# A change to a kernel

A Trainium2 kernel in Tile for eight cores. Each change is traced through the code before it is run; then its result is given, and at the end why.

## The inputs

From the reference program:

~~~python
D_MODEL = 1024
BATCH = 1
SEQ = 256
DEPTH = 1
POOL_WIDTH = 512
POOL_WINDOWS = (2, 4, 8, 16)
POOL_GROUPS = len(POOL_WINDOWS)
POOL_GROUP_WIDTH = POOL_WIDTH // POOL_GROUPS
N_HEADS = 8
HEAD_DIM = 64
ATTN_WIDTH = N_HEADS * HEAD_DIM
N_IDX_HEADS = 4
IDX_DIM = 64
IDX_SCALE = (IDX_DIM ** -0.5) * (N_IDX_HEADS ** -0.5)
ATTN_SCALE = HEAD_DIM ** -0.5
TOPK_MAX = 256
Q_BLOCK = 128
REL_BUCKETS = 32
REL_MAX_DIST = 128
N_BRANCHES = 2
N_EXPERTS = 32
TOP_K_EXPERTS = 4
D_FF = D_MODEL
SWIGLU_LIMIT = 7.0
SWIGLU_ALPHA = 1.702
RMS_EPS = 1e-5
NEG_BIG = -1e30
SPLIT_SIZES = (POOL_WIDTH, ATTN_WIDTH, ATTN_WIDTH, ATTN_WIDTH,
               N_IDX_HEADS * IDX_DIM, IDX_DIM, N_IDX_HEADS, N_BRANCHES * D_MODEL)
D_IN = sum(SPLIT_SIZES)
kernel_name = "hybrid_pool_dsa_gated_moe_block"
_drawn_inputs = setup_float32
def setup_float32(seed: int = 0) -> dict:
    key = jax.random.key(0)
    ks = jax.random.split(key, 20)
    f32 = jnp.float32
    nrm = lambda k, shape, sc: jax.random.normal(k, shape, f32) * sc
    return {
        "x": nrm(ks[0], (BATCH, SEQ, D_MODEL), 1.0),
        "mix_norm": 1.0 + nrm(ks[1], (DEPTH, D_MODEL), 0.02),
        "w_in": nrm(ks[2], (DEPTH, D_MODEL, D_IN), D_MODEL ** -0.5),
        "pool_w": nrm(ks[3], (DEPTH, POOL_GROUPS, POOL_GROUP_WIDTH, POOL_GROUP_WIDTH), POOL_GROUP_WIDTH ** -0.5),
        "pool_scale": 1.0 + nrm(ks[4], (DEPTH, POOL_WIDTH), 0.1),
        "w_branch_pool": nrm(ks[5], (DEPTH, POOL_WIDTH, D_MODEL), POOL_WIDTH ** -0.5),
        "w_branch_attn": nrm(ks[6], (DEPTH, ATTN_WIDTH, D_MODEL), ATTN_WIDTH ** -0.5),
        "rel_bias": nrm(ks[7], (REL_BUCKETS, N_HEADS), 0.5),
        "w_out": nrm(ks[8], (DEPTH, D_MODEL, D_MODEL), D_MODEL ** -0.5),
        "ffn_norm": 1.0 + nrm(ks[9], (DEPTH, D_MODEL), 0.02),
        "w_router": nrm(ks[10], (DEPTH, D_MODEL, N_EXPERTS), D_MODEL ** -0.5),
        "b_router": nrm(ks[11], (DEPTH, N_EXPERTS), 0.01),
        "w1": nrm(ks[12], (DEPTH, N_EXPERTS, D_MODEL, 2 * D_FF), D_MODEL ** -0.5),
        "b1": nrm(ks[13], (DEPTH, N_EXPERTS, 2 * D_FF), 0.01),
        "w2": nrm(ks[14], (DEPTH, N_EXPERTS, D_FF, D_MODEL), D_FF ** -0.5),
        "b2": nrm(ks[15], (DEPTH, N_EXPERTS, D_MODEL), 0.01),
        "final_norm": 1.0 + nrm(ks[16], (D_MODEL,), 0.02),
    }
def setup_float32(seed=0):
    import zlib
    import numpy as np
    out = dict(_drawn_inputs(seed))
    spreads = {}
    factors = {'b1': 8.0, 'b2': 8.0, 'final_norm': 2.854}
    for name, (base, spread) in spreads.items():
        noise = np.random.default_rng([zlib.crc32(name.encode()), seed]).standard_normal(out[name].shape)
        drawn = base * np.exp(spread * noise) if base else spread * noise
        out[name] = __import__('jax').numpy.asarray(drawn.astype(out[name].dtype))
    for name, factor in factors.items():
        out[name] = (out[name] * factor).astype(out[name].dtype)
    return out
def setup_inputs():
    return {k: jnp.asarray(v).astype(jnp.bfloat16) for k, v in setup_float32(0).items()}
~~~

## The kernel

This version passes the check below.

~~~python
import math
from contextlib import ExitStack, nullcontext
import numpy as np
import concourse.bass as bass
from concourse import mybir
from concourse.kernels.custom_comms import mesh
BF = mybir.dt.bfloat16
F16 = mybir.dt.float16
F32 = mybir.dt.float32
ALU = mybir.AluOpType
ACTF = mybir.ActivationFunctionType
AX = mybir.AxisListType
ALL = ("core_a", "core_b", "hbm")
GROUPS = [list(range(8))]
NEG = -1e30
SENT = -3e38
CAP = 64
NS = 56
EPS = 1e-5
NBUF = 56
NBUF2 = 8
INFLIGHT = 4
def input_shard_spec():
    return {
        "pool_w": (None, ("core_a", "core_b"), None, "hbm"),
        "pool_scale": (None, ALL),
        "w_branch_pool": (None, None, ALL),
        "w_branch_attn": (None, None, ALL),
        "rel_bias": (None, ALL),
        "w_out": (None, ALL, None),
        "w1": (None, ALL, None, None),
        "b1": (None, ALL, None),
        "w2": (None, ALL, None, None),
        "b2": (None, ALL, None),
    }
def _bucket(n):
    n = np.maximum(n, 0)
    nf = np.maximum(n, 1).astype(np.float32)
    large = 16 + (np.log(nf / np.float32(16)) / np.float32(math.log(128 / 16)) * np.float32(16)).astype(np.int32)
    return np.where(n < 16, n, np.minimum(large, 31))
def _onehot():
    import ml_dtypes
    bf = ml_dtypes.bfloat16
    dist = 255 - np.arange(512)
    onehot = np.zeros((32, 512), np.float32)
    onehot[_bucket(dist), np.arange(512)] = 1.0
    return onehot.astype(bf)
def kernel(tc, ins, outs):
    nc = tc.nc
    out = outs[0]
    onehot_d = nc.inline_tensor(_onehot(), name="c_onehot")
    skew_d = nc.dram_tensor("skew_scratch", [1, 512], BF)
    w_in = ins["w_in"][0]
    w_in_k = w_in.rearrange("(k p) c -> p k c", p=128)
    pid = nc.sync.partition_id()
    pid_v = nc.vector.partition_id()
    pid_g = nc.gpsimd.partition_id()
    pg = pid // 2
    streams = (f"s{i}" for i in range(16))
    es = ExitStack()
    sb = es.enter_context(tc.tile_pool(name="sb", bufs=1))
    wp = es.enter_context(tc.tile_pool(name="wp", bufs=NBUF))
    mm = ExitStack()
    ea = ExitStack()
    A = ea.enter_context(tc.tile_pool(name="A", bufs=1))
    ps = mm.enter_context(tc.tile_pool(name="ps", bufs=1, space=bass.MemoryType.PSUM))
    def psum(name, tag, shape, dt=F32):
        return ps.tile(shape, dt, name=name, tag=tag)
    ld = nc.sync.dma_start
    gg = A.tile([16, 128], BF, name="gg")
    nc.scalar.dma_start(gg[0:8, :], ins["mix_norm"][0].rearrange("(k p) -> k p", p=128))
    nc.scalar.dma_start(gg[8:16, :], ins["ffn_norm"][0].rearrange("(k p) -> k p", p=128))
    xt = A.tile([128, 2, 1024], BF, name="xt")
    for t in range(2):
        ld(xt[:, t, :], ins["x"][0, t * 128 : (t + 1) * 128, :])
    widx = A.tile([128, 8, 324], BF, name="widx")
    ld(widx[:], w_in_k[:, :, 2048:2372])
    relb = A.tile([32, 1], BF, name="relb")
    ld(relb[:], ins["rel_bias"][:, :])
    oneh = A.tile([32, 512], BF, name="oneh")
    ld(oneh[:], onehot_d[:, :])
    wqkv = A.tile([128, 8, 3, 64], BF, name="wqkv")
    for j in (0, 1):
        ld(wqkv[:, :, j, :], w_in_k[:, :, bass.ds(pid * 64 + (512 + 512 * j), 64)])
    ld(wqkv[:, :, 2, :], w_in_k[:, :, bass.ds(pid * 64 + 1536, 64)])
    psc = A.tile([128, 1], BF, name="psc")
    ld(psc[0:64, :], ins["pool_scale"][0].rearrange("(p o) -> p o", o=1))
    wpool = A.tile([128, 8, 128], BF, name="wpool")
    ld(wpool[:], w_in_k[:, :, bass.ds(pg * 128, 128)])
    gq = sb.tile([4, 2, 256], BF, name="gq")
    ld(gq[:, 0, :], ins["ffn_norm"][0].rearrange("(q f) -> q f", q=4))
    ld(gq[:, 1, :], ins["final_norm"][:].rearrange("(q f) -> q f", q=4))
    wgate = A.tile([128, 8, 2, 128], BF, name="wgate")
    ld(wgate[:, :, 0, :], w_in_k[:, :, bass.ds(pid * 128 + 2372, 128)])
    poolw = A.tile([128, 64], BF, name="poolw")
    ld(poolw[:], ins["pool_w"][0, 0])
    ld(wgate[:, :, 1, :], w_in_k[:, :, bass.ds(pid * 128 + 3396, 128)])
    br = sb.tile([1, 32], BF, name="br")
    ld(br[:], ins["b_router"][0:1, :])
    wbr = sb.tile([128, 2, 4, 128], BF, name="wbr")
    ld(wbr[:, 1], ins["w_branch_pool"][0].rearrange("(q b) d -> q b d", b=4))
    ld(wbr[:, 0], ins["w_branch_attn"][0].rearrange("(q b) d -> q b d", b=4))
    wout = sb.tile([128, 1024], BF, name="wout")
    ld(wout[:], ins["w_out"][0])
    wr = sb.tile([128, 8, 32], BF, name="wr")
    ld(wr[:], ins["w_router"][0].rearrange("(k p) e -> p k e", p=128))
    bb = sb.tile([128, 2048], BF, name="bb")
    b1s, b2s = bb[0:4, :], bb[32:36, 0:1024]
    ld(b1s, ins["b1"][0])
    ld(b2s, ins["b2"][0])
    last = []
    def load_piece(n, src):
        second = NBUF <= len(last) < NBUF + NBUF2
        t = (wp2[0] if second else wp).tile([128, 1024], BF, name="wch", tag="wch2" if second else "wch")
        view = t[:] if n is None else t[:, 0 : 256 * n].rearrange("p (j d) -> p j d", j=n)
        i_ = nc.sync.dma_start(view, src)
        if len(last) >= INFLIGHT:
            tc.add_manual_dep(
                i_.ins,
                last[-INFLIGHT].ins.name,
                mybir.DependencyInfo(mybir.DependencyClass.Sync, mybir.DependencyReason.DATA),
                reason="pace",
            )
        last.append(i_)
        return view
    wp2 = []
    w1c, w2c = [], []
    def load_expert(e, up_only=None):
        if up_only is not False:
            w1c.append(
                [[load_piece(None, ins["w1"][0, e, 128 * k : 128 * k + 128, 1024 * i : 1024 * i + 1024]) for k in range(8)] for i in range(2)]
            )
        if up_only:
            return
        w2v = ins["w2"][0, e].rearrange("(h f p) d -> h p f d", h=2, p=128)
        def w2_piece(qq, h, c):
            return load_piece(4, w2v[h][:, :, 512 * c + 256 * qq : 512 * c + 256 * qq + 256])
        def w2_half(qq, h, c):
            return [load_piece(2, w2v[h][:, 2 * i : 2 * i + 2, 512 * c + 256 * qq : 512 * c + 256 * qq + 256]) for i in range(2)]
        if e < 3:
            w2c.append([[[w2_piece(qq, h, c) for c in range(2)] for h in range(2)] for qq in range(2)])
        else:
            w2c.append([[[w2_piece(0, h, c) for c in range(2)] for h in range(2)], [[[w2_piece(1, h, c)] if h + c < 2 else w2_half(1, h, c) for h in range(2)] for c in range(2)]])
    mhalf = sb.tile([128, 2], F32, name="mhalf")
    nc.gpsimd.memset(mhalf[:], -0.5)
    identf = sb.tile([128, 128], F32, name="identf")
    nc.gpsimd.memset(identf[:], 1.0)
    nc.gpsimd.affine_select(identf[:], identf[:], [[-1, 128]], ALU.is_equal, 0.0, base=0, channel_multiplier=1)
    identb = A.tile([128, 128], BF, name="identb")
    identh = sb.tile([128, 128], F16, name="identh")
    nc.vector.tensor_copy(identb[:], identf[:])
    nc.vector.tensor_copy(identh[:], identf[:])
    cneg = A.tile([128, 2, 256], F32, name="cneg")
    nc.gpsimd.memset(cneg[:], 0.0)
    for t in range(2):
        nc.gpsimd.affine_select(cneg[:, t, :], cneg[:, t, :], [[-1, 256]], ALU.is_ge, NEG, base=128 * t, channel_multiplier=1)
    onesh = sb.tile([128, 128], F16, name="onesh")
    nc.gpsimd.memset(onesh[:], 1.0)
    utri = sb.tile([128, 128], F16, name="utri")
    nc.gpsimd.affine_select(utri[:], onesh[:], [[1, 128]], ALU.is_gt, 0.0, base=0, channel_multiplier=-1)
    iota = sb.tile([128, CAP], F32, name="iota")
    nc.gpsimd.iota(iota[:], [[1, CAP]], base=0, channel_multiplier=0, allow_small_or_imprecise_dtypes=True)
    eq = sb.tile([4, 2, 4, 16], BF, name="eq")
    nc.gpsimd.memset(eq[:], 1.0)
    nc.gpsimd.affine_select(eq[:], eq[:], [[0, 2], [-1, 4], [0, 16]], ALU.is_equal, 0.0, base=0, channel_multiplier=1)
    ones1 = sb.tile([1, 32], F32, name="ones1")
    nc.gpsimd.memset(ones1[:], 1.0)
    warm = A.tile([1, 1], F32, name="warm")
    nc.scalar.activation(warm[:], mhalf[0:1, 0:1], ACTF.Exp)
    def rsqrt(dst, src):
        n, w = src.shape
        nc.gpsimd.tensor_scalar(dst[:], src[:], EPS, None, ALU.add)
        nc.gpsimd.tensor_tensor(dst[:], dst[:], mhalf[0:n, 0:w], ALU.pow)
    PE = mybir.EngineType.PE
    order = ExitStack()
    order.enter_context(tc.manual_schedule(engines={PE}))
    dummy = A.tile([128, 256], BF, name="dummy")
    nc.vector.memset(dummy[:], 0.0)
    spin = psum("spin", "bk6", [128, 256])
    def keep_busy(n, dst):
        for _ in range(n):
            nc.tensor.matmul(dst, dummy[:, 0:128], dummy[:], start=True, stop=True, skip_group_check=True)
    keep_busy(14, spin[:])
    gT_ps = psum("gT_ps", "bk2", [128, 16], BF)
    nc.tensor.transpose(gT_ps[:], gg[:], identb[0:16, 0:16])
    gT = sb.tile([128, 16], F32, name="gT")
    nc.vector.tensor_copy(gT[:], gT_ps[:])
    xhi = A.tile([128, 8, 256], F16, name="xhi")
    xlo = A.tile([128, 8, 256], F16, name="xlo")
    ss = A.tile([128, 2], F32, name="ss")
    rstd = sb.tile([128, 2], F32, name="rstd")
    xgs = []
    for t in range(2):
        pT = psum(f"pT{t}", f"bk{t}", [128, 8, 128], BF)
        for k in range(8):
            nc.tensor.transpose(pT[:, k, :], xt[:, t, 128 * k : 128 * k + 128], identb[:])
        for h in range(2):
            sl = slice(4 * h, 4 * h + 4)
            xg = A.tile([128, 4, 128], F32, name=f"xg{t}{h}")
            nc.vector.tensor_tensor(xg[:], pT[:, sl], gT[:, 4 * h : 4 * h + 4].unsqueeze(2).to_broadcast([128, 4, 128]), ALU.mult)
            nc.scalar.copy(xhi[:, sl, 128 * t : 128 * t + 128], xg[:])
            xgs.append((t, h, sl, xg))
    keep_busy(14, spin[:])
    for t, h, sl, xg in xgs:
        hi = xhi[:, sl, 128 * t : 128 * t + 128]
        lo_i = (nc.gpsimd if h else nc.vector).tensor_tensor(xlo[:, sl, 128 * t : 128 * t + 128], xg[:], hi, ALU.subtract)
    def later(i_):
        tc.add_manual_dep(i_.ins, lo_i.ins.name, mybir.DependencyInfo(mybir.DependencyClass.Sync, mybir.DependencyReason.DATA), reason="after the index")
    for t in range(2):
        junk = A.tile([128, 1024], BF, name=f"junk{t}", tag="junk")
        nc.scalar.activation(junk[:], xt[:, t, :], ACTF.Square, scale=1.0 / 32, accum_out=ss[:, t : t + 1])
    rsqrt(rstd, ss)
    def proj(pst, w, src=None, first=True, last=True):
        src = xhi if src is None else src
        for k in range(8):
            for o, w_ in zip(pst, w):
                nc.tensor.matmul(o, w_(k), src[:, k, :], start=(first and k == 0), stop=(last and k == 7), skip_group_check=True)
    qi = A.tile([128, 2, 256], F32, name="qi")
    ki = A.tile([128, 256], F32, name="ki")
    pk = psum("pk", "bk3", [128, 256])
    pq = [psum(f"pq{h}", f"bk{4 + h}", [128, 256]) for h in range(2)]
    idx = [([pk[0:64, :], pk[64:128, :]], [lambda k: widx[:, k, 256:320]] * 2)]
    for h in range(2):
        idx.append(([pq[h][:]], [lambda k, h=h: widx[:, k, 128 * h : 128 * h + 128]]))
    for pst, w in idx:
        proj(pst, w, xhi, True, False)
    rr_ps = psum("rr_ps", "bk7", [128, 512])
    nc.tensor.matmul(rr_ps[0:1, :], relb[:], oneh[:], start=True, stop=True)
    for pst, w in idx:
        proj(pst, w, xlo, False, True)
    rbc_ps = psum("rbc_ps", "bk2", [128, 256])
    for t in range(2):
        nc.tensor.matmul(rbc_ps[:, 128 * t : 128 * t + 128], rstd[:, t : t + 1].to_broadcast([128, 128]), identf[:], start=True, stop=True)
    rbc = A.tile([128, 256], F32, name="rbc")
    nc.scalar.copy(rbc[:], rbc_ps[:])
    nc.vector.tensor_tensor(ki[:], pk[:], rbc[:], ALU.mult)
    for h in range(2):
        nc.scalar.copy(qi[:, h, :], pq[h][:])
    wi = A.tile([128, 2, 4], F32, name="wi")
    pw = psum("pwi", "bk6", [128, 2, 4])
    for t in range(2):
        for i, src in enumerate((xhi, xlo)):
            for k in range(8):
                nc.tensor.matmul(pw[:, t, :], src[:, k, 128 * t : 128 * t + 128], widx[:, k, 320:324], start=(i + k == 0), stop=(i == 1 and k == 7))
    nc.vector.tensor_copy(wi[:], pw[:])
    score = []
    for t in (1, 0):
        S = 128 * (t + 1)
        banks = [psum(f"sc{t}_{j}", f"bk{(0 if t else 2) + j}", [128, 2, 256]) for j in range(2)]
        for h in range(4):
            j, i = h % 2, h // 2
            nc.tensor.matmul(
                banks[j][:, i, 0:S],
                qi[64 * j : 64 * j + 64, i, 128 * t : 128 * t + 128],
                ki[64 * j : 64 * j + 64, 0:S],
                start=True,
                stop=True,
                skip_group_check=True,
            )
        acc = cneg[:, t, 0:S]
        for h in range(4):
            j, i = h % 2, h // 2
            r = A.tile([128, 256], F32, name=f"relu{t}{h}", tag=f"relu{h}")
            nc.scalar.activation(r[:, 0:S], banks[j][:, i, 0:S], ACTF.Relu)
            a = A.tile([128, 256], F32, name=f"acc{t}{h}", tag=f"acc{t}{h % 2}")
            nc.vector.scalar_tensor_tensor(a[:, 0:S], r[:, 0:S], wi[:, t, h : h + 1], acc, ALU.mult, ALU.add)
            acc = a[:, 0:S]
        score.append((t, S, acc))
    order.close()
    rr = A.tile([1, 512], BF, name="rr")
    nc.scalar.copy(rr[:], rr_ps[0:1, :])
    nc.gpsimd.dma_start(skew_d[:], rr[:])
    hank = A.tile([128, 2, 256], BF, name="hank")
    for t in range(2):
        whole = skew_d[:]
        nc.gpsimd.dma_start(hank[:, t, :], bass.AP(tensor=whole.tensor, offset=whole.offset + 128 - 128 * t, ap=[[1, 128], [1, 256]]))
    flip = A.tile([128, 128], BF, name="flip")
    nc.gpsimd.memset(flip[:], 1.0)
    nc.gpsimd.affine_select(flip[:], flip[:], [[1, 128]], ALU.is_equal, 0.0, base=-127, channel_multiplier=1)
    qT = A.tile([64, 256], F16, name="qT")
    kT = A.tile([64, 256], F16, name="kT")
    pqk = psum("pqk", "bk4", [128, 256])
    pk2 = psum("pk2", "bk5", [128, 256])
    proj([pqk[0:64, :]], [lambda k: wqkv[:, k, 0, :]])
    proj([pk2[0:64, :]], [lambda k: wqkv[:, k, 1, :]])
    nc.vector.scalar_tensor_tensor(qT[:], pqk[0:64, :], 0.125, rbc[0:64, :], ALU.mult, ALU.mult)
    nc.vector.tensor_tensor(kT[:], pk2[0:64, :], rbc[0:64, :], ALU.mult)
    v = A.tile([128, 2, 64], F16, name="v")
    u = A.tile([128, 2, 128], F16, name="u")
    for t in range(2):
        pt = psum(f"ptok{t}", f"bk{6 + t}", [128, 192])
        for k in range(8):
            nc.tensor.matmul(pt[:, 0:64], xhi[:, k, 128 * t : 128 * t + 128], wqkv[:, k, 2, :], start=(k == 0), stop=(k == 7), skip_group_check=True)
            nc.tensor.matmul(pt[:, 64:192], xhi[:, k, 128 * t : 128 * t + 128], wpool[:, k, :], start=False, stop=(k == 7), skip_group_check=True)
        nc.scalar.mul(v[:, t, :], pt[:, 0:64], rstd[:, t : t + 1])
        nc.scalar.mul(u[:, t, :], pt[:, 64:192], rstd[:, t : t + 1])
    sg = sb.tile([128, 2, 256], F32, name="sg")
    for b in range(2):
        p = psum(f"pg{b}", f"bk{6 + b}", [128, 256])
        proj([p[:]], [lambda k, b=b: wgate[:, k, b, :]])
        zg = A.tile([128, 256], F32, name=f"zg{b}")
        nc.vector.tensor_tensor(zg[:], p[:], rbc[:], ALU.mult)
        nc.scalar.activation(sg[:, b, :], zg[:], ACTF.Tanh, scale=0.5)
        nc.gpsimd.tensor_scalar(sg[:, b, :], sg[:, b, :], 0.5, 0.5, ALU.mult, ALU.add)
    b1_ps = psum("b1_ps", "bk4", [128, 16, 4], BF)
    for ff in range(16):
        nc.tensor.transpose(b1_ps[:, ff, :], b1s[:, 128 * ff : 128 * ff + 128], identb[0:4, 0:4])
    b1T = sb.tile([128, 16, 4], F32, name="b1T")
    nc.scalar.copy(b1T[:], b1_ps[:])
    own = A.tile([128, 2, 2, 16], BF, name="own")
    eq16 = sb.tile([128, 16], F32, name="eq16")
    nc.vector.reduce_sum(eq16[:], identf[:].rearrange("p (b j) -> p j b", j=16), axis=mybir.AxisListType.X)
    fold = sb.tile([128, 2, 2, 16], F16, name="fold")
    later(nc.gpsimd.memset(own[:], 0.0))
    later(nc.gpsimd.memset(fold[:], 0.0))
    for j in range(2):
        nc.gpsimd.tensor_copy(own[:, j, j, :], identf[:, bass.ds(pid_g * 16, 16)])
        nc.gpsimd.tensor_copy(fold[:, j, j, :], eq16[:])
    wtab = A.tile([128, 2, 4], F32, name="wtab")
    for i in range(4):
        later(nc.gpsimd.memset(wtab[:, 0, i : i + 1], float(2 << i)))
        later(nc.gpsimd.memset(wtab[:, 1, i : i + 1], 1.0 / (2 << i)))
    wv, wi_ = (wtab[:, i, bass.ds(pid_g // 2, 1)] for i in range(2))
    band = A.tile([128, 256], F32, name="band")
    later(nc.gpsimd.iota(band[:], [[1, 256]], base=0, channel_multiplier=-1, allow_small_or_imprecise_dtypes=True))
    nc.gpsimd.tensor_scalar(band[:], band[:], wv, wi_, ALU.is_lt, ALU.mult)
    nc.gpsimd.affine_select(band[:], band[:], [[1, 256]], ALU.is_ge, 0.0, base=0, channel_multiplier=-1)
    first = A.tile([128, 16], F32, name="first")
    later(nc.gpsimd.iota(first[:], [[1, 16]], base=1, channel_multiplier=0, allow_small_or_imprecise_dtypes=True))
    nc.vector.reciprocal(first[:], first[:])
    nc.gpsimd.tensor_scalar(first[:], first[:], wi_, wv, ALU.max, ALU.mult)
    nc.gpsimd.tensor_tensor(first[:], first[:], band[:, 0:16], ALU.mult)
    apool = A.tile([128, 3, 128], F16, name="apool")
    nc.gpsimd.tensor_tensor(apool[:, 2, :], band[:, 0:128], identf[:], ALU.subtract)
    nc.gpsimd.tensor_copy(apool[:, 1, :], band[:, 128:256])
    nc.gpsimd.tensor_copy(apool[:, 0, 16:128], apool[:, 2, 16:128])
    nc.gpsimd.tensor_tensor(apool[:, 0, 0:16], first[:], identf[:, 0:16], ALU.subtract)
    mine_p = sb.tile([64, 256], F16, name="mine_p")
    mine_a = sb.tile([64, 256], F16, name="mine_a")
    pp = psum("pp", "bk5", [128, 256])
    nc.tensor.matmul(pp[:], u[:, 0, :], apool[:, 0:2, :].rearrange("p a t -> p (a t)"), start=True, stop=False, skip_group_check=True)
    nc.tensor.matmul(pp[:, 128:256], u[:, 1, :], apool[:, 2, :], start=False, stop=True, skip_group_check=True)
    pooled = A.tile([128, 256], F16, name="pooled")
    nc.scalar.copy(pooled[:], pp[:])
    pm = psum("pm", "bk6", [128, 256])
    nc.tensor.matmul(pm[0:64, :], poolw[:], pooled[:], start=True, stop=True)
    pscf = A.tile([128, 1], F32, name="pscf")
    nc.gpsimd.tensor_copy(pscf[0:64, :], psc[0:64, :])
    nc.scalar.mul(mine_p[:], pm[0:64, :], pscf[0:64, 0:1])
    every = sb.tile([128, 2, 4, 256], F16, name="every")
    def exchange_channels(i, mine):
        mesh.tile_mesh_allgather_device(
            tc, every[:, i], mine[:], "R (a b) f -> S (R a) b f", sizes={"a": 16, "b": 4}, replica_groups=GROUPS, stream=next(streams)
        )
    exchange_channels(1, mine_p)
    ownv = own[:].rearrange("p j i m -> p j (i m)")
    foldv = fold[:].rearrange("p j i m -> p j (i m)")
    def fold_rows(pz, land, extra):
        for j in range(2):
            for t in range(2):
                for q2 in range(2):
                    m = 2 * t + q2
                    q = 2 * q2 + j
                    if land is None:
                        l, rows = ownv[:, j, :], extra[:, t, 256 * q : 256 * q + 256]
                    else:
                        l, rows = foldv[:, j, :], land[:, t, 256 * q : 256 * q + 256]
                    nc.tensor.matmul(
                        pz[32 * m : 32 * m + 32, :], l, rows, start=(land is None and j == 0), stop=(j == 1), skip_group_check=True, tile_position=(0, 32 * m)
                    )
    po_ = psum("pown", "bk5", [128, 256])
    fold_rows(po_, None, xt)
    xown = sb.tile([128, 256], F32, name="xown")
    nc.scalar.copy(xown[:], po_[:])
    lgb = []
    for t, S, _ in score:
        pl = psum(f"pl{t}", f"bk{7 if t else 4}", [128, 256])
        nc.tensor.matmul(pl[:, 0:S], qT[:, 128 * t : 128 * t + 128], kT[:, 0:S], start=True, stop=False)
        nc.tensor.matmul(pl[:, 0:S], flip[:], hank[:, t, 0:S], start=False, stop=True)
        l = A.tile([128, 256], F32, name=f"lgb{t}")
        nc.vector.tensor_tensor(l[:, 0:S], pl[:, 0:S], cneg[:, t, 0:S], ALU.add)
        lgb.append(l)
    for (t, S, work), l in zip(score, lgb):
        m8 = A.tile([128, 8], F32, name=f"m8_{t}")
        for r in range(8):
            nc.vector.max(m8[:], work)
            nc.vector.match_replace(work, m8[:], work, SENT)
        l2 = A.tile([128, 256], F32, name=f"l2_{t}", tag=f"relu{2 * t}")
        nc.vector.tensor_scalar(l2[:, 0:S], work, SENT, NEG, ALU.not_equal, ALU.mult)
        m = A.tile([128, 1], F32, name=f"m_{t}")
        l3 = A.tile([128, 256], F32, name=f"l3_{t}", tag=f"relu{2 * t + 1}")
        nc.vector.tensor_tensor_reduce(l3[:, 0:S], l2[:, 0:S], l[:, 0:S], 1.0, SENT, ALU.add, ALU.max, m[:])
        nc.vector.tensor_scalar(m[:], m[:], -1.0, None, ALU.mult)
        p = A.tile([128, 256], F16, name=f"p_{t}")
        den = A.tile([128, 1], F32, name=f"den_{t}")
        nc.scalar.activation(p[:, 0:S], l3[:, 0:S], ACTF.Exp, bias=m[:], accum_out=den[:])
        nc.vector.reciprocal(den[:], den[:])
        nc.vector.tensor_scalar(p[:, 0:S], p[:, 0:S], den[:], None, ALU.mult)
        pTp = psum(f"pTp{t}", f"bk{0 + t}", [128, 2, 128], F16)
        pTs = A.tile([128, 2, 128], F16, name=f"pTs{t}")
        for c in range(t + 1):
            nc.tensor.transpose(pTp[:, c, :], p[:, 128 * c : 128 * c + 128], identh[:])
        nc.scalar.copy(pTs[:, 0 : t + 1, :], pTp[:, 0 : t + 1, :])
        po = psum(f"po{t}", f"bk{2 + t}", [128, 128])
        for c in range(t + 1):
            nc.tensor.matmul(po[0:64, :], v[:, c, :], pTs[:, c, :], start=(c == 0), stop=(c == t))
        nc.scalar.copy(mine_a[:, 128 * t : 128 * t + 128], po[0:64, :])
    spin1 = psum("spin1", "bk7", [128, 256])
    for _ in range(18):
        nc.tensor.matmul(spin1[:], p[:, 0:128], hank[:, 0, :], start=True, stop=True, skip_group_check=True)
    exchange_channels(0, mine_a)
    ea.close()
    B = es.enter_context(tc.tile_pool(name="B", bufs=1, reuse_waits="tile"))
    wp2.append(es.enter_context(tc.tile_pool(name="wp2", bufs=NBUF2, reuse_waits="tile")))
    same = B.tile([128, 2, 128], F32, name="same")
    nc.gpsimd.memset(same[:], 0.0)
    for t in range(2):
        rows = slice(64 * t, 64 * t + 64)
        src = eq16[rows, :].unsqueeze(1).to_broadcast([64, 4, 16])
        nc.gpsimd.tensor_copy(same[rows, 0, rows].rearrange("p (q r) -> p q r", q=4), src)
        nc.gpsimd.tensor_copy(same[rows, 1, :].rearrange("p (b t r) -> p b t r", b=4, t=2)[:, :, t, :], src)
    gq_ps = psum("gq_ps", "bk6", [128, 2, 256])
    nc.tensor.matmul(gq_ps[:].rearrange("p a f -> p (a f)"), eq[:].rearrange("q t r p -> q (t r p)"), gq[:].rearrange("q a f -> q (a f)"), start=True, stop=True)
    gl = B.tile([128, 2, 256], F32, name="gl")
    nc.scalar.copy(gl[:], gq_ps[:])
    wrf = B.tile([128, 8, 32], F32, name="wrf")
    nc.gpsimd.tensor_copy(wrf[:], wr[:])
    brf = B.tile([1, 32], F32, name="brf")
    nc.gpsimd.tensor_copy(brf[:], br[:])
    brb_ps = psum("brb_ps", "bk7", [128, 32])
    nc.tensor.matmul(brb_ps[0:32, :], ones1[:], brf[:], start=True, stop=True)
    brb = B.tile([32, 32], F32, name="brb")
    nc.scalar.copy(brb[:], brb_ps[0:32, :])
    yp = psum("yp", "bk5", [128, 256])
    ya = psum("ya", "bk6", [128, 256])
    for i, y_ in ((1, yp), (0, ya)):
        for b in range(4):
            nc.tensor.matmul(y_[:], wbr[:, i, b, :], every[:, i, b, :], start=(b == 0), stop=(b == 3))
    m0 = B.tile([128, 256], F32, name="m0")
    m1 = B.tile([128, 256], F32, name="m1")
    mg = B.tile([128, 256], F16, name="mg")
    nc.vector.tensor_tensor(m0[:], yp[:], sg[:, 0, :], ALU.mult)
    part = B.tile([128, 2, 1024], F16, name="part", tag="part")
    for t in range(2):
        sl = slice(128 * t, 128 * t + 128)
        nc.vector.tensor_tensor(m1[:, sl], ya[:, sl], sg[:, 1, sl], ALU.mult)
        nc.vector.tensor_tensor(mg[:, sl], m0[:, sl], m1[:, sl], ALU.add)
        for d in range(2):
            po = psum(f"pw{t}{d}", f"bk{2 * t + d}", [128, 512])
            nc.tensor.matmul(po[:], mg[:, sl], wout[:, 512 * d : 512 * d + 512], start=True, stop=True)
            (nc.vector.tensor_copy if d else nc.scalar.copy)(part[:, t, 512 * d : 512 * d + 512], po[:])
    land = B.tile([128, 2, 1024], F16, name="land", tag="land")
    mesh.tile_mesh_alltoall_device(tc, land[:], part[:], "R (S p) t f -> S (R p) t f", sizes={"p": 16}, replica_groups=GROUPS, stream=next(streams))
    px = psum("px", "bk4", [128, 256])
    nc.tensor.matmul(px[:], identf[:], xown[:], start=True, stop=False, skip_group_check=True)
    fold_rows(px, land, None)
    x1 = B.tile([128, 256], F32, name="x1")
    nc.vector.tensor_copy(x1[:], px[:])
    jk = B.tile([128, 256], F32, name="jk")
    st = B.tile([128, 2], F32, name="st")
    nc.scalar.activation(jk[:], px[:], ACTF.Square, scale=1.0 / 32, accum_out=st[:, 0:1])
    def row_rstd(pst, st, name, n=2):
        for a in range(n):
            nc.tensor.matmul(pst[:, a : a + 1], same[:, a, :], st[:, 0:1], start=True, stop=True)
        r = B.tile([128, 2], F32, name=name)
        nc.vector.tensor_scalar(r[:, 0:n], pst[:, 0:n], EPS, None, ALU.add)
        nc.gpsimd.tensor_tensor(r[:, 0:n], r[:, 0:n], mhalf[:, 0:n], ALU.pow)
        return r
    r1 = row_rstd(psum("s1", "bk5", [128, 2]), st, "r1")
    hT_ps = psum("hT_ps", "bk6", [128, 2, 128])
    hT = B.tile([128, 4, 2, 2, 16], F32, name="hT")
    for c in range(2):
        nc.tensor.transpose(hT_ps[:, c, :], x1[:, 128 * c : 128 * c + 128], identf[:])
        nc.vector.tensor_tensor(
            hT[:, :, c].rearrange("p q t r -> p t q r"),
            hT_ps[:, c, :].rearrange("p (t q r) -> p t q r", t=2, q=4),
            gT[:, 8:16].rearrange("p (q c) -> p c q", c=2)[:, c].unsqueeze(1).unsqueeze(3).to_broadcast([128, 2, 4, 16]),
            ALU.mult,
        )
    rl = psum("rl", "bk7", [128, 32])
    for k in range(8):
        nc.tensor.matmul(rl[0:32, :], hT[:, k // 2, k % 2].rearrange("p t r -> p (t r)"), wrf[:, k, :], start=(k == 0), stop=(k == 7))
    h2 = B.tile([128, 256], F16, name="h2")
    nc.vector.scalar_tensor_tensor(h2[:], x1[:], r1[:, 0:1], gl[:, 0, :], ALU.mult, ALU.mult)
    hall = B.tile([128, 2, 1024], F16, name="hall", tag="hall")
    mesh.tile_mesh_allgather_device(
        tc, hall[:], h2[:], "R (t q p) f -> S (R p) t (q f)", sizes={"t": 2, "q": 4, "p": 16}, replica_groups=GROUPS, stream=next(streams)
    )
    lg = B.tile([32, 40], F32, name="lg")
    nc.gpsimd.memset(lg[:, 32:40], -2e38)
    nc.vector.scalar_tensor_tensor(lg[:, 0:32], rl[0:32, :], r1[0:32, 1:2], brb[:], ALU.mult, ALU.add)
    t8 = B.tile([32, 8], F32, name="t8")
    nc.vector.max(t8[:], lg[:, 0:32])
    ng = B.tile([32, 1], F32, name="ng")
    nc.vector.tensor_scalar(ng[:], t8[:, 0:1], -1.0, None, ALU.mult)
    ex = B.tile([32, 32], F32, name="ex")
    nc.scalar.activation(ex[:], lg[:, 0:32], ACTF.Exp, bias=ng[:])
    lg2 = B.tile([32, 40], F32, name="lg2")
    nc.vector.memset(t8[:, 4:8], -2e38)
    nc.vector.match_replace(lg2[:], t8[:], lg[:], SENT)
    es_ = B.tile([32, 1], F32, name="es")
    nc.vector.scalar_tensor_tensor(ex[:], lg2[:, 0:32], SENT, ex[:], ALU.is_equal, ALU.mult, accum_out=es_[:])
    nc.vector.reciprocal(es_[:], es_[:])
    cmb = B.tile([32, 32], F16, name="cmb")
    nc.vector.tensor_scalar(cmb[:], ex[:], es_[:], None, ALU.mult)
    call = B.tile([128, 2, 32], F16, name="call")
    mesh.tile_mesh_allgather_device(tc, call[:], cmb[:], "R (t p) e -> S (R p) t e", sizes={"t": 2}, replica_groups=GROUPS, stream=next(streams))
    spin2 = psum("spin2", "bk4", [128, 256])
    for _ in range(26):
        nc.tensor.matmul(spin2[:], h2[:, 0:128], h2[:], start=True, stop=True, skip_group_check=True)
    load_expert(0)
    load_expert(1)
    load_expert(2)
    load_expert(3)
    mm.close()
    pe = es.enter_context(tc.tile_pool(name="pe", bufs=1, space=bass.MemoryType.PSUM))
    comb = B.tile([128, 2, 4], F32, name="comb")
    nc.vector.tensor_copy(comb[:], call[:, :, bass.ds(pid_v * 4, 4)])
    half = B.tile([128, 2, 4], F32, name="half")
    nc.gpsimd.tensor_scalar(half[:], comb[:], 0.5, None, ALU.mult)
    mask = B.tile([128, 2, 4], F16, name="mask")
    nc.vector.tensor_scalar(mask[:], comb[:], 0.0, None, ALU.is_gt)
    ppos = pe.tile([128, 3, 4], F32, name="ppos", tag="pa0")
    nc.tensor.matmul(ppos[:, 0, :], utri[:], mask[:, 0, :], start=True, stop=True)
    nc.tensor.matmul(ppos[:, 1, :], onesh[:], mask[:, 0, :], start=True, stop=False)
    nc.tensor.matmul(ppos[:, 1, :], utri[:], mask[:, 1, :], start=False, stop=True)
    for t in range(2):
        nc.tensor.matmul(ppos[:, 2, :], onesh[:], mask[:, t, :], start=(t == 0), stop=(t == 1))
    pos = B.tile([128, 2, 4], F32, name="pos")
    nc.vector.scalar_tensor_tensor(pos[:], ppos[:, 0:2, :], 1.0, mask[:], ALU.add, ALU.mult)
    nc.vector.tensor_scalar(pos[:], pos[:], -1.0, None, ALU.add)
    cnt = B.tile([1, 4], F32, name="cnt")
    nc.scalar.copy(cnt[:], ppos[0:1, 2, :])
    P = B.tile([128, 2, 4, NS], F16, name="P")
    PG = B.tile([128, 2, 4, 2, CAP], F16, name="PG")
    nc.gpsimd.memset(PG[:, :, :, :, NS:].rearrange("p t e c s -> p (t e c) s"), 0.0)
    for t in range(2):
        nc.vector.tensor_tensor(
            P[:, t],
            iota[:, 0:NS].unsqueeze(1).to_broadcast([128, 4, NS]),
            pos[:, t, :].unsqueeze(2).to_broadcast([128, 4, NS]),
            ALU.is_equal,
        )
        for c in range(2):
            nc.gpsimd.tensor_tensor(PG[:, t, :, c, 0:NS], P[:, t], half[:, t, :].unsqueeze(2).to_broadcast([128, 4, NS]), ALU.mult)
    hsel = B.tile([128, 8, 4 * NS], F16, name="hsel")
    dtags = ("y0", "y1", "pa1", "pa0")
    for d2 in range(4):
        ph = pe.tile([128, 2, 256], F32, name=f"ph{d2}", tag=dtags[d2])[:, :, 0 : 4 * NS]
        for i in range(2):
            d = 2 * d2 + i
            for t in range(2):
                nc.tensor.matmul(
                    ph[:, i, :], hall[:, t, 128 * d : 128 * d + 128], P[:, t].rearrange("p e s -> p (e s)"), start=(t == 0), stop=(t == 1)
                )
        (nc.scalar.copy if d2 % 2 else nc.vector.tensor_copy)(hsel[:, 2 * d2 : 2 * d2 + 2, :], ph)
    gs, acts = {}, {}
    def project(e, i):
        p_ = pe.tile([128, 8, 64], F32, name=f"pa{e}{i}", tag=f"pa{i}")[:, :, 0:NS]
        for k in range(8):
            for f in range(8):
                nc.tensor.matmul(
                    p_[:, f, :], w1c[e][i][k][:, 128 * f : 128 * f + 128], hsel[:, k, NS * e : NS * e + NS], start=(k == 0 and f == 0), stop=(k == 7), skip_group_check=True
                )
        return p_
    def act_tile(name, n, tag, bufs):
        a_ = B.tile([128, n, CAP], BF, name=name, tag=tag, bufs=bufs)
        nc.gpsimd.memset(a_[:, :, NS:], 0.0)
        return a_
    def activate(e, i, p_):
        x = B.tile([128, 8, NS], F32, name=f"x{e}{i}", tag=f"up{i}")
        if e == 3 and i == 1:
            for h in range(2):
                fs = slice(4 * h, 4 * h + 4)
                nc.vector.tensor_tensor(x[:, fs, :], p_[:, fs, :], bias1(e, i)[:, fs, :], ALU.add)
                up(acts[e, h][:, :, 0:NS], x[:, fs, :], gs[e][:, fs, :])
            return
        nc.vector.tensor_tensor(x[:], p_[:], bias1(e, i), ALU.add)
        if i == 0:
            gs[e] = B.tile([128, 8, NS], F32, name=f"gs{e}", tag="gs", bufs=2)
            gate(gs[e][:], x[:])
        else:
            acts[e] = act_tile(f"act{e}", 8, "act", 2)
            up(acts[e][:, :, 0:NS], x[:], gs[e][:])
    def up_or_gate(e, i):
        activate(e, i, project(e, i))
    def gate(dst, x):
        th = B.tile([128, 512], F32, name="th", tag="th")
        th = th[0 : x.shape[0], 0 : math.prod(x.shape[1:])]
        if len(x.shape) == 3:
            th = th.rearrange("p (f s) -> p f s", s=x.shape[2])
        nc.vector.tensor_scalar(x, x, 7.0, None, ALU.min)
        nc.scalar.activation(th, x, ACTF.Tanh, scale=0.851)
        nc.vector.scalar_tensor_tensor(dst, th, 1.0, x, ALU.add, ALU.mult)
    def up(dst, x, g):
        nc.vector.tensor_scalar(x, x, 7.0, -7.0, ALU.min, ALU.max)
        nc.vector.scalar_tensor_tensor(dst, x, 1.0, g, ALU.add, ALU.mult)
    def bias1(e, i):
        return b1T[:, 8 * i : 8 * i + 8, e].unsqueeze(2).to_broadcast([128, 8, NS])
    def extra_pass(e, posx):
        Px = B.tile([128, 2, 64], F16, name="Px")
        PGx = B.tile([128, 2, 64], F16, name="PGx")
        for t in range(2):
            nc.vector.tensor_scalar(Px[:, t, :], iota[:], posx[:, t, bass.ds(e, 1)], None, ALU.is_equal)
            nc.vector.tensor_scalar(PGx[:, t, :], Px[:, t, :], half[:, t, bass.ds(e, 1)], None, ALU.mult)
        hx = pe.tile([128, 8, 64], F32, name="hx", tag="y0")
        for d in range(8):
            for t in range(2):
                nc.tensor.matmul(hx[:, d, :], hall[:, t, 128 * d : 128 * d + 128], Px[:, t, :], start=(t == 0), stop=(t == 1))
        hs = B.tile([128, 8, 64], F16, name="hs", tag="hs")
        nc.vector.tensor_copy(hs[:], hx[:])
        gx = pe.tile([64, 256], F16, name="gx", tag="y1")
        for t in range(2):
            nc.tensor.transpose(gx[:, 128 * t : 128 * t + 128], PGx[:, t], identh[:])
        Gx = B.tile([64, 256], F16, name="Gx")
        nc.vector.tensor_copy(Gx[:], gx[:])
        def piece(src, name):
            x = B.tile([128, 1024], BF, name=name, tag="wx", bufs=2)
            nc.gpsimd.dma_start(x[:], src)
            return x
        b1x = B.tile([64, 2048], BF, name="b1x", tag="part")
        nc.gpsimd.dma_start(b1x[:], ins["b1"][0, bass.ds(e, 1), :].to_broadcast([64, 2048]))
        gsx = B.tile([64, 1024], F32, name="gsx", tag="land")
        ax = B.tile([64, 1024], F16, name="ax", tag="ax")
        for i in range(2):
            px_ = [pe.tile([64, 512], F32, name=f"px{i}{j}", tag=f"y{j}") for j in range(2)]
            for k in range(8):
                w = piece(ins["w1"][0, bass.ds(e, 1), 128 * k : 128 * k + 128, 1024 * i : 1024 * i + 1024].rearrange("a p f -> (a p) f"), f"wx{i}{k}")
                for j in range(2):
                    nc.tensor.matmul(px_[j][:], hs[:, k, :], w[:, 512 * j : 512 * j + 512], start=(k == 0), stop=(k == 7))
            for j in range(2):
                sl = slice(512 * j, 512 * j + 512)
                x = B.tile([64, 512], F32, name=f"xx{i}{j}", tag="xx")
                nc.vector.tensor_tensor(x[0:64, :], px_[j][:], b1x[:, 1024 * i + 512 * j : 1024 * i + 512 * j + 512], ALU.add)
                if i == 0:
                    gate(gsx[:, sl], x[0:64, :])
                else:
                    up(ax[:, sl], x[0:64, :], gsx[:, sl])
        at = pe.tile([128, 8, 64], F16, name="at", tag="y0")
        for f in range(8):
            nc.tensor.transpose(at[:, f, :], ax[:, 128 * f : 128 * f + 128], identh[0:64, 0:64])
        aT = B.tile([128, 8, 64], F16, name="aT", tag="hs")
        nc.vector.tensor_copy(aT[:], at[:])
        yx = [pe.tile([64, 512], F32, name=f"yx{c}", tag=f"y{1 - c}") for c in range(2)]
        for f in range(8):
            w = piece(ins["w2"][0, bass.ds(e, 1), 128 * f : 128 * f + 128, :].rearrange("a p f -> (a p) f"), f"wy{f}")
            for c in range(2):
                nc.tensor.matmul(yx[c][:], aT[:, f, :], w[:, 512 * c : 512 * c + 512], start=(f == 0), stop=(f == 7))
        ys = B.tile([64, 2, 512], F16, name="ys", tag="ax")
        for c in range(2):
            nc.scalar.copy(ys[:, c, :], yx[c][:])
            for t in range(2):
                nc.tensor.matmul(acc[t][c][:], Gx[:, 128 * t : 128 * t + 128], ys[:, c, :], start=False, stop=False, skip_group_check=True)
    def combine(qq, py, e):
        y = B.tile([128, 256], F16, name=f"y{qq}{e}", tag="ysb", bufs=2)
        nc.scalar.copy(y[:], py[:])
        for t in range(2):
            for c in range(2):
                nc.tensor.matmul(
                    acc[t][c][:, 256 * qq : 256 * qq + 256],
                    G[64 * c : 64 * c + 64, e, 128 * t : 128 * t + 128],
                    y[64 * c : 64 * c + 64, :],
                    start=False,
                    stop=e == 3,
                    skip_group_check=True,
                )
    def down_pair(e, qq, h, py, act):
        for f in range(4):
            for c in range(2):
                nc.tensor.matmul(
                    py[64 * c : 64 * c + 64, :], act[:, f, :], w2c[e][qq][h][c][:, f, :], start=(h + f == 0), stop=(h == 1 and f == 3), skip_group_check=True
                )
    def down(e):
        for qq in range(2):
            py = pe.tile([128, 256], F32, name=f"py{e}{qq}", tag=f"y{qq}")
            for h in range(2):
                down_pair(e, qq, h, py, acts[e][:, 4 * h : 4 * h + 4, :])
            combine(qq, py, e)
    up_or_gate(0, 0)
    G = B.tile([128, 4, 256], F16, name="G")
    cTt = B.tile([128, 256], F16, name="cT")
    cT = cTt[32:36, :]
    for t in range(2):
        pgt = pe.tile([128, 4, 128], F16, name=f"pgt{t}", tag=f"y{t}")
        for e in range(4):
            nc.tensor.transpose(pgt[:, e, :], PG[:, t, e].rearrange("p c s -> p (c s)"), identh[:])
        nc.vector.tensor_copy(G[:, :, 128 * t : 128 * t + 128], pgt[:])
    more = B.tile([1, 4], F32, name="more")
    most = B.tile([1, 1], F32, name="most")
    nc.vector.reduce_max(most[:], cnt[:], axis=mybir.AxisListType.X)
    for i in range(4):
        nc.gpsimd.tensor_scalar(more[:, i : i + 1], most[:], float(NS + CAP * i), None, ALU.is_gt)
    nc.gpsimd.tensor_tensor(more[:, 0:2], more[:, 0:2], more[:, 2:4], ALU.add)
    nc.gpsimd.tensor_tensor(more[:, 0:1], more[:, 0:1], more[:, 1:2], ALU.add)
    morei = B.tile([1, 1], mybir.dt.int32, name="morei")
    nc.gpsimd.tensor_copy(morei[:], more[:, 0:1])
    combh = B.tile([128, 2, 4], F16, name="combh")
    nc.gpsimd.tensor_copy(combh[:], comb[:])
    pctt = pe.tile([128, 256], F16, name="pct", tag="y1")
    pct = pctt[32:36, :]
    for t in range(2):
        nc.tensor.transpose(pct[:, 128 * t : 128 * t + 128], combh[:, t, :], identh[:])
    nc.scalar.copy(cT, pct)
    acc = [[pe.tile([128, 512], F32, name=f"acc{t}{c}", tag=f"o{2 * t + c}") for c in range(2)] for t in range(2)]
    for t in range(2):
        for c in range(2):
            nc.tensor.matmul(acc[t][c][:], cT[:, 128 * t : 128 * t + 128], b2s[:, 512 * c : 512 * c + 512], start=True, stop=False, skip_group_check=True)
    up_or_gate(0, 1)
    for e in range(3):
        up_or_gate(e + 1, 0)
        down(e)
        if e < 2:
            up_or_gate(e + 1, 1)
    passes = nc.values_load_multi_w_load_instructions(morei[0:1, 0:1], min_val=0, max_val=4, skip_runtime_bounds_check_because="a sum of four comparisons")[1][0]
    order = ExitStack()
    order.enter_context(tc.manual_schedule(engines={PE}))
    last_up = project(3, 1)
    pz = pe.tile([128, 256], F32, name="pz", tag="pa0")
    nc.tensor.matmul(pz[:], identf[:], x1[:], start=True, stop=False, skip_group_check=True)
    spin3 = pe.tile([128, 256], F32, name="spin3", tag="y1")
    def keep_busy(n, dst):
        for _ in range(n):
            nc.tensor.matmul(dst, hsel[:, 0, 0:128], hsel[:, 1, :], start=True, stop=True, skip_group_check=True)
    keep_busy(5, spin3[:, 0 : 4 * NS])
    acts[3, 0], acts[3, 1] = (act_tile(f"act3{h}", 4, f"act3{h}", 1) for h in range(2))
    with tc.If(passes > 0):
        posx = B.tile([128, 2, 4], F32, name="posx")
        nc.vector.tensor_scalar(posx[:], pos[:], float(CAP - NS), None, ALU.add)
        with tc.For_i(0, passes):
            nc.vector.tensor_scalar(posx[:], posx[:], -float(CAP), None, ALU.add)
            with tc.For_i(0, 4) as e_:
                extra_pass(e_, posx)
    mo = B.tile([128, 2, 2, 2, 256], F16, name="mo", tag="part")
    land2 = B.tile([128, 2, 2, 2, 256], F16, name="land2", tag="land")
    order.enter_context(tc.manual_schedule(engines={mybir.EngineType.Activation, mybir.EngineType.DVE}))
    activate(3, 1, last_up)
    eps = B.tile([128, 1], F32, name="eps")
    nc.gpsimd.memset(eps[:], EPS)
    root = B.tile([128, 1], F32, name="root")
    nc.scalar.activation(root[:], acts[3, 1][:, 0, 0:1], ACTF.Sqrt, bias=eps[:], scale=0.0)
    def send(qq, cs):
        for t in range(2):
            for c in cs:
                (nc.vector.tensor_copy if (c if len(cs) > 1 else 1 - t) else nc.scalar.copy)(mo[:, qq, t, c, :], acc[t][c][:, 256 * qq : 256 * qq + 256])
        sl = slice(cs[0], cs[-1] + 1)
        mesh.tile_mesh_alltoall_device(
            tc,
            land2[:, qq, :, sl, :].rearrange("p t c f -> p t (c f)") if len(cs) > 1 else land2[:, qq, :, cs[0], :],
            mo[:, qq, :, sl, :].rearrange("p t c f -> p t (c f)") if len(cs) > 1 else mo[:, qq, :, cs[0], :],
            "R (S p) t f -> S (R p) t f",
            sizes={"p": 16},
            replica_groups=GROUPS,
            stream=next(streams),
        )
    def w_solo(c, h, f):
        pieces = w2c[3][1][c][h]
        return pieces[f * len(pieces) // 4][:, f % (4 // len(pieces)), :]
    def down_solo(c, ends, py):
        for f in range(4):
            for h in range(2):
                if f < ends[h]:
                    nc.tensor.matmul(
                        py[64 * h : 64 * h + 64, :], acts[3, h][:, f, :], w_solo(c, h, f), start=(f == 0), stop=(f == ends[h] - 1), skip_group_check=True
                    )
    def spread():
        for t in range(2):
            for f in range(2):
                nc.tensor.matmul(acc[t][1][:, 256:512], ga[:, f, 128 * t : 128 * t + 128], w_solo(1, 1, 2 + f), start=False, stop=False, skip_group_check=True)
    def combine_solo(c, y):
        for t in range(2):
            nc.tensor.matmul(acc[t][c][:, 256:512], G[:, 3, 128 * t : 128 * t + 128], y[:], start=False, stop=True, skip_group_check=True)
    acT = B.tile([64, 2, 128], F16, name="acT")
    ga = B.tile([128, 2, 256], F16, name="ga")
    py = pe.tile([128, 256], F32, name="py30", tag="y0")
    pga = pe.tile([128, 2, 256], F32, name="pga", tag="y1")
    ptr = pe.tile([64, 2, 128], F32, name="ptr", tag="pa1")
    down_pair(3, 0, 0, py, acts[3, 0])
    down_pair(3, 0, 1, py, acts[3, 1])
    for f in range(2):
        nc.tensor.matmul(ptr[:, f, :], acts[3, 1][:, 2 + f, :], identh[:], start=(f == 0), stop=(f == 1), skip_group_check=True)
    keep_busy(2, pga[:, 0, 0 : 4 * NS])
    nc.vector.tensor_copy(acT[:], ptr[:])
    combine(0, py, 3)
    for f in range(2):
        nc.tensor.matmul(pga[:, f, :], acT[:, f, :], G[0:64, 3, :], start=(f == 0), stop=(f == 1), skip_group_check=True)
    send(0, (0, 1))
    pyc = [pe.tile([128, 256], F32, name=f"py31{c}", tag="y0" if c else "pa1") for c in range(2)]
    ysc = [B.tile([128, 256], F16, name=f"ys{c}", tag="ysb", bufs=2) for c in range(2)]
    nc.vector.tensor_copy(ga[:], pga[:])
    down_solo(0, (4, 4), pyc[0])
    nc.scalar.copy(ysc[0][:], pyc[0][:])
    down_solo(1, (4, 2), pyc[1])
    nc.scalar.copy(ysc[1][:], pyc[1][:])
    combine_solo(0, ysc[0])
    send(1, (0,))
    spread()
    combine_solo(1, ysc[1])
    send(1, (1,))
    keep_busy(2, pyc[0][:, 0 : 4 * NS])
    def fold_in(qq, c):
        for t in range(2):
            m = 2 * t + c
            nc.tensor.matmul(
                pz[32 * m : 32 * m + 32, :], foldv[:, qq, :], land2[:, qq, t, c, :], start=False, stop=(qq == 1), skip_group_check=True, tile_position=(0, 32 * m)
            )
    fold_in(0, 0)
    fold_in(0, 1)
    fold_in(1, 0)
    keep_busy(1, pyc[0][:, 0 : 4 * NS])
    fold_in(1, 1)
    st2 = B.tile([128, 2], F32, name="st2")
    nc.scalar.activation(jk[:], pz[:], ACTF.Square, scale=1.0 / 32, accum_out=st2[:, 0:1])
    zg = B.tile([128, 256], F32, name="zg")
    nc.vector.tensor_tensor(zg[:], pz[:], gl[:, 1, :], ALU.mult)
    ps2 = pe.tile([128, 2], F32, name="s2", tag="y0")
    nc.tensor.matmul(ps2[:, 0:1], same[:, 0, :], st2[:, 0:1], start=True, stop=True)
    nc.scalar.activation(root[:], ps2[:, 0:1], ACTF.Sqrt, bias=eps[:])
    fo = B.tile([128, 256], BF, name="fo")
    nc.vector.reciprocal(root[:], root[:])
    nc.vector.tensor_scalar(fo[:], zg[:], root[:], None, ALU.mult)
    order.close()
    fall = B.tile([128, 2, 1024], BF, name="fall", tag="hall")
    for i in range(4):
        t, sl = i // 2, slice(512 * (i % 2), 512 * (i % 2) + 512)
        mesh.tile_mesh_allgather_device(
            tc, fall[:, t, sl], fo[32 * i : 32 * i + 32, :], "R (q p) f -> S (R p) (q f)", sizes={"q": 2, "p": 16}, replica_groups=GROUPS, stream=next(streams)
        )
        (nc.scalar if i % 2 else nc.sync).dma_start(out[0, 128 * t : 128 * t + 128, sl], fall[:, t, sl])
    es.close()
~~~

## The check

Each version is built for the chip and then run in the instruction-level simulator with its race detector on. The run must end, and the outputs must be finite and agree with the reference within bounds. A version can fail by a data race, a semaphore race, a deadlock, NaN or inf, wrong values, a read of memory that it has not written, or a refusal by the build. The simulator fills memory that was never written with NaN and refuses most reads of bytes that still belong to an earlier tile. Tile gives a tile its slot at its first write; tiles of one tag take their slots in the order in which the code first writes them, while other ready work may be reordered; a deadlock over slots is found when the kernel is built.

## Change 1, to the kernel above

~~~diff
--- before.py
+++ after.py
@@ -562,6 +562,11 @@
                 nc.tensor.matmul(
                     p_[:, f, :], w1c[e][i][k][:, 128 * f : 128 * f + 128], hsel[:, k, NS * e : NS * e + NS], start=(k == 0 and f == 0), stop=(k == 7), skip_group_check=True
                 )
+            if (e, i, k) == (3, 1, 0):
+                for f in range(8):
+                    nc.tensor.matmul(
+                        p_[:, f, :], b1s[:, 1024 + 128 * f : 1152 + 128 * f], identh[0:4, 3:4].to_broadcast([4, NS]), start=False, stop=False, skip_group_check=True
+                    )
         return p_
     def act_tile(name, n, tag, bufs):
         a_ = B.tile([128, n, CAP], BF, name=name, tag=tag, bufs=bufs)
@@ -572,8 +577,7 @@
         if e == 3 and i == 1:
             for h in range(2):
                 fs = slice(4 * h, 4 * h + 4)
-                nc.vector.tensor_tensor(x[:, fs, :], p_[:, fs, :], bias1(e, i)[:, fs, :], ALU.add)
-                up(acts[e, h][:, :, 0:NS], x[:, fs, :], gs[e][:, fs, :])
+                up(acts[e, h][:, :, 0:NS], x[:, fs, :], gs[e][:, fs, :], p_[:, fs, :])
             return
         nc.vector.tensor_tensor(x[:], p_[:], bias1(e, i), ALU.add)
         if i == 0:
@@ -592,8 +596,8 @@
         nc.vector.tensor_scalar(x, x, 7.0, None, ALU.min)
         nc.scalar.activation(th, x, ACTF.Tanh, scale=0.851)
         nc.vector.scalar_tensor_tensor(dst, th, 1.0, x, ALU.add, ALU.mult)
-    def up(dst, x, g):
-        nc.vector.tensor_scalar(x, x, 7.0, -7.0, ALU.min, ALU.max)
+    def up(dst, x, g, src=None):
+        nc.vector.tensor_scalar(x, x if src is None else src, 7.0, -7.0, ALU.min, ALU.max)
         nc.vector.scalar_tensor_tensor(dst, x, 1.0, g, ALU.add, ALU.mult)
     def bias1(e, i):
         return b1T[:, 8 * i : 8 * i + 8, e].unsqueeze(2).to_broadcast([128, 8, NS])
@@ -723,6 +727,7 @@
             nc.tensor.matmul(dst, hsel[:, 0, 0:128], hsel[:, 1, :], start=True, stop=True, skip_group_check=True)
     keep_busy(5, spin3[:, 0 : 4 * NS])
     acts[3, 0], acts[3, 1] = (act_tile(f"act3{h}", 4, f"act3{h}", 1) for h in range(2))
+    activate(3, 1, last_up)
     with tc.If(passes > 0):
         posx = B.tile([128, 2, 4], F32, name="posx")
         nc.vector.tensor_scalar(posx[:], pos[:], float(CAP - NS), None, ALU.add)
@@ -733,11 +738,10 @@
     mo = B.tile([128, 2, 2, 2, 256], F16, name="mo", tag="part")
     land2 = B.tile([128, 2, 2, 2, 256], F16, name="land2", tag="land")
     order.enter_context(tc.manual_schedule(engines={mybir.EngineType.Activation, mybir.EngineType.DVE}))
-    activate(3, 1, last_up)
     eps = B.tile([128, 1], F32, name="eps")
     nc.gpsimd.memset(eps[:], EPS)
     root = B.tile([128, 1], F32, name="root")
-    nc.scalar.activation(root[:], acts[3, 1][:, 0, 0:1], ACTF.Sqrt, bias=eps[:], scale=0.0)
+    nc.scalar.activation(root[:], acts[3, 1][:, 0, 0:1], ACTF.Abs_reciprocal_sqrt, bias=eps[:], scale=0.0)
     def send(qq, cs):
         for t in range(2):
             for c in cs:
@@ -814,10 +818,9 @@
     nc.vector.tensor_tensor(zg[:], pz[:], gl[:, 1, :], ALU.mult)
     ps2 = pe.tile([128, 2], F32, name="s2", tag="y0")
     nc.tensor.matmul(ps2[:, 0:1], same[:, 0, :], st2[:, 0:1], start=True, stop=True)
-    nc.scalar.activation(root[:], ps2[:, 0:1], ACTF.Sqrt, bias=eps[:])
+    nc.scalar.activation(root[:], ps2[:, 0:1], ACTF.Abs_reciprocal_sqrt, bias=eps[:])
     fo = B.tile([128, 256], BF, name="fo")
-    nc.vector.reciprocal(root[:], root[:])
-    nc.vector.tensor_scalar(fo[:], zg[:], root[:], None, ALU.mult)
+    nc.scalar.activation(fo[:], zg[:], ACTF.Copy, scale=root[:])
     order.close()
     fall = B.tile([128, 2, 1024], BF, name="fall", tag="hall")
     for i in range(4):
~~~

### Trace

1. The hunks in order.
 - `project` gains eight matmuls at `(e, i, k) == (3, 1, 0)`, from `b1s` (`bb` partitions 0-3, BF) and a broadcast column of `identh` (F16), into the `pa1` PSUM tile.
 - `activate` drops the bias add for the (3, 1) halves and passes `p_[:, fs, :]` to `up`.
 - `up` gains `src`, the input of its first op.
 - `activate(3, 1, last_up)` moves from after the `tc.If` to before it, and so out of the Activation/DVE manual schedule.
 - The first `root` write uses `Abs_reciprocal_sqrt`.
 - The second `root` write does the same, the reciprocal goes, and `fo` is written by ScalarE `Copy` with `scale=root[:]`.

2. Shapes of the bias matmul. The stationary operand `b1s[:, 1024 + 128 * f : 1152 + 128 * f]` is [4, 128]. With f = 0 it covers columns 1024 to 1151, with f = 3 columns 1408 to 1535, with f = 7 columns 1920 to 2047, and `bb` has 2048 columns. The moving operand is `identh[0:4, 3:4].to_broadcast([4, NS])`, [4, 56]. Both start at partition 0 with four partitions, so contraction lengths agree. The output `p_[:, f, :]` is [128, 56]. The BF/F16 mixture is the one already used by `w1c` against `hsel`, so no fp32 operand meets a 16-bit one.

3. Is the value the right bias? `identh` is the identity, so column 3 is 1 at partition 3 and 0 at partitions 0, 1, 2. The product is `b1[3, 1024 + 128f + p]` in each of the 56 columns. The removed operand was `b1T[:, 8 + f, 3]`, and `b1T` came from transposing `b1s[:, 128 * ff : ...]` with ff = 8 + f, which is the same element. Every b1 value is BF and is multiplied by 1.0, so the product is exact.

4. Does the bias survive in PSUM? `p_` is [128, 8, 64] F32, 2048 bytes, one bank. At k = 0, f = 0 has `start=True`, which clears the written bits of the bank. f = 1 to 7 at k = 0 find their columns clear and overwrite. The new block stands after the inner f loop of k = 0, so all eight column ranges are already written when the bias matmuls run with `start=False`, and they add. k = 1 to 7 add on top. No further start comes. Had the bias been put between f = 0 and f = 7, a later overwrite could have dropped it, but it is not. PE order is held: `last_up = project(3, 1)` is inside `tc.manual_schedule(engines={PE})`, and the Trainium skill's PSUM page says matmuls complete in program order.

5. Are the bytes of `b1s` and `identh` still theirs at this time? `bb` and `identh` come from `sb`, opened at the start and closed only by `es.close()`, with bufs=1 and separate names. `b1s` is filled by `ld(b1s, ins["b1"][0])`; `b2s` occupies partitions 32-35 of the same tile and is not touched. `identb`, which lies in the closed pool `A`, is not the tile used. No stale read arises.

6. The new `up`. `x` is [128, 8, 56] F32, tag `up1`; its first write is now `tensor_scalar(x[:, fs, :], p_[:, fs, :], 7.0, -7.0, min, max)`. One tensor input from PSUM, output in SBUF: legal on VectorE. For h = 0, fs = 0:4, for h = 1, fs = 4:8; each half is written before the second op of the same half reads it. Earlier `up(acts[e]..., x[:], gs[e][:])` passes no `src` and stays in place; `extra_pass` also calls `up` with three arguments. Result: clamp(p + b1), as before. The gate order is unaltered, since `gs[3]` comes from `up_or_gate(3, 0)` in the loop at e = 2.

7. The moved call. What does `activate(3, 1, ...)` need? `last_up` is projected, `acts[3, 0]` and `acts[3, 1]` are made on the line above with their pads zeroed, and `gs[3]` exists. Could the `If` body overwrite something it produced? `extra_pass` uses tags `hs`, `wx`, `part`, `land`, `ax`, `xx`, `th` and default-named tiles in B, and `y0`, `y1` in `pe`. None is `up1`, `gs`, `act30`, `act31`, or `pa1`. The `If` accumulates into `acc`, which the activation does not touch.

8. Slots and cycles. `pa1` is next taken by `ptr`, first written by PE after `down_pair(3, 0, 1, ...)`, which itself waits on `acts[3, 1]`. The reader of `last_up` is now earlier in the code than before, so its release cannot come to depend on a later PE instruction. DVE in the activation waits only for `project(3, 1)` and earlier work; `pz` and `keep_busy` write `pa0` and `y1`. Dropping the DVE manual order for these four ops leaves Tile's dependencies, which keep x before act. No cycle.

9. The `pa1` bank: DVE reads it while PE writes `pa0` and `y1`, different tiles, and two live tiles never share a bank. Nothing collides.

10. `Abs_reciprocal_sqrt` warm-up: `scale=0.0`, bias `eps` = 1e-5, so the argument is 1e-5 and the result about 316, finite. `acts[3, 1][:, 0, 0:1]` is written (column 0 is below NS). Second use: the argument is mean square + 1e-5, positive, giving 1/sqrt directly. The former path was sqrt then reciprocal: equal in meaning, so dropping `nc.vector.reciprocal` is consistent. The skill's ScalarE page names `Rsqrt` and `Reciprocal` as inaccurate; of this function it does not say anything. That leaves whether the build or simulator accepts it and how accurate it is; the printed lines do not settle this.

11. `fo`: `activation(fo[:], zg[:], ACTF.Copy, scale=root[:])`. `root` is [128, 1] F32, one value per partition, an allowed pointer scale; `zg` is F32 SBUF and `fo` BF. This has the form of `nc.scalar.mul(v[:, t, :], pt[:, 0:64], rstd[:, t : t + 1])`. The skill warns that an unsynchronised per-partition scalar can be read stale by the next op of the same engine. Here the read-after-write on `root` is between two named tile accesses, so Tile tracks it and sets the wait. `zg` from DVE to ScalarE is likewise tracked. The allgather reads `fo` afterwards, under the same name.

12. Does manual ordering of Activation deadlock at the tail? ScalarE order: Square into `st2`, root, fo. DVE: `zg`. PE: `ps2` after `st2`. Root waits on `ps2`, fo waits on `zg` and root. All edges point forward.

13. Weighing. Arithmetic, accumulation and lifetimes close. The riskiest new access is the `start=False` bias matmul into `p_`, closed by `start=(k == 0 and f == 0)` together with the placement after the full f loop of k = 0. What remains is the acceptance and precision of `Abs_reciprocal_sqrt`, whose fault would appear as a build refusal or wrong values. The forecast is that the version passes.

Verdict before the run: it passes the check (chance of passing: 80 in 100).

### Result

The version passed the check.

## Why change 1 passed

A near version deadlocked:

~~~text
concourse.bass_interp.DeadlockException: Deadlock detected!
Tile ya_737 (needed by I-742, InstMatmult from kernel.py::438) is waiting for a slot of tag 'bk6' of pool 'ps' (bufs=1); all of that tag's slots are held by gq_ps_724.
If the tiles on a line above must be live at the same time, raise bufs= for their tag or give some of them another tag.
Core 0, ins I-711, BassTilePoolBoundary (release boundary of pool A) from kernel.py::412 deadlocked waiting for instruction I-1810, InstMatmult from kernel.py::563 to complete in instruction I-711
[cut]
~~~

From that version to this one:

~~~diff
--- before.py
+++ after.py
@@ -558,15 +558,14 @@
     def project(e, i):
         p_ = pe.tile([128, 8, 64], F32, name=f"pa{e}{i}", tag=f"pa{i}")[:, :, 0:NS]
-        last = e == 3 and i == 1
-        if last:
-            for f in range(8):
-                nc.tensor.matmul(
-                    p_[:, f, :], b1s[:, 1024 + 128 * f : 1152 + 128 * f], identb[0:4, 3:4].to_broadcast([4, NS]), start=(f == 0), stop=False, skip_group_check=True
-                )
         for k in range(8):
             for f in range(8):
                 nc.tensor.matmul(
-                    p_[:, f, :], w1c[e][i][k][:, 128 * f : 128 * f + 128], hsel[:, k, NS * e : NS * e + NS], start=(k == 0 and f == 0 and not last), stop=(k == 7), skip_group_check=True
+                    p_[:, f, :], w1c[e][i][k][:, 128 * f : 128 * f + 128], hsel[:, k, NS * e : NS * e + NS], start=(k == 0 and f == 0), stop=(k == 7), skip_group_check=True
                 )
+            if (e, i, k) == (3, 1, 0):
+                for f in range(8):
+                    nc.tensor.matmul(
+                        p_[:, f, :], b1s[:, 1024 + 128 * f : 1152 + 128 * f], identh[0:4, 3:4].to_broadcast([4, NS]), start=False, stop=False, skip_group_check=True
+                    )
         return p_
     def act_tile(name, n, tag, bufs):
~~~

The place that could most easily have broken is the lifetime of the new matmul's small operand. This version reads `identh[0:4, 3:4]`, and `identh` is allocated by `sb.tile(...)`. Pool `sb` is entered on `es` and closes only at `es.close()`.

The near version read `identb[0:4, 3:4]` in the same late matmul. `identb` is an `A` tile, and `ea.close()` comes right after `exchange_channels(0, mine_a)`, long before `project(3, 1)`. In the message, I-711, the release boundary of pool A, waits for I-1810, the matmul at kernel.py::563. Counting from the printed hunk header, that is the bias matmul.

The pool opened next is `B`. Its first tiles need A's release; `gl` is one, and its copy is the reader of `gq_ps`. While that copy waits, `gq_ps` keeps the one `bk6` slot, so `ya` cannot start. The late matmul depends, through `mg`, `land`, `hall` and the earlier tiles of its tag `pa1`, on `ya`. The links through `gl` and `mg` are read from the code; the message is cut.

The deciding rule is that a tile's release depends on all its accessors. It follows from the message and the code. The same diff also moves the bias after `k == 0` and changes `start=`; no run separates that, but the message, as far as it is printed, names only a slot and a release. The build refused the near version, so nothing reached a chip.

The trace in hindsight. Step 5 decided it: "`identb`, which lies in the closed pool `A`, is not the tile used" names the exact line that differs. It closed the matter as a stale read; the near version shows that the failure would have been a deadlock at build time instead. Step 8 looked for cycles among the late tiles and not over a pool's release, and step 13 ranked the `start=False` placement as riskiest, which the near message does not mention.

One sentence of step 4 is false: "Had the bias been put between f = 0 and f = 7, a later overwrite could have dropped it". After the one `start=True`, a bias matmul that came first on a column range would find the bits clear, overwrite and set them, and the weight matmul would then add to it. Only a bias matmul before that start could be lost, so the placement after the full f loop, which step 13 also leans on, is safe but not needed. The other steps hold.

Step 10 left acceptance and accuracy of `Abs_reciprocal_sqrt` open. The pass settles both for the build and simulator; on the chip not run.

To carry over. When a change adds a late read of a constant tile, check that the tile's pool is still open there: a read after the pool's close makes the release wait on later work, and a pool that reuses the space can then deadlock the build.
